# A change to a kernel

A Trainium2 kernel in Tile. Each change is traced through the code before it is run; then its result is given, and at the end why.

## The inputs

From the reference program:

~~~python
D_MODEL = 1024
BATCH = 1
SEQ = 1024
DEPTH = 1
HEAD_DIM = 64
D_MIX = D_MODEL
GDN_HEADS = (D_MIX // 2) // HEAD_DIM
GDN_WIDTH = GDN_HEADS * HEAD_DIM
SWA_Q_HEADS = (D_MIX - GDN_WIDTH) // HEAD_DIM
SWA_KV_HEADS = 2
SWA_GROUP = SWA_Q_HEADS // SWA_KV_HEADS
SWA_WIDTH = SWA_Q_HEADS * HEAD_DIM
SWA_KV_WIDTH = SWA_KV_HEADS * HEAD_DIM
WINDOW = 128
CONV_WIDTH = 4
CHUNK = 64
D_FF = ((8 * D_MODEL // 3 + 255) // 256) * 256
PROJ_WIDTH = 4 * GDN_WIDTH + 2 * GDN_HEADS + SWA_WIDTH + 2 * SWA_KV_WIDTH
EPS = 1e-6
kernel_name = 'hymba_gdn_swa_adaln'
_drawn_inputs = setup_inputs
def setup_inputs(seed: int = 0) -> dict:
    key = jax.random.key(seed)
    ks = jax.random.split(key, 20)
    f32 = jnp.float32
    nrm = lambda k, shape, scale: jax.random.normal(k, shape, f32) * scale
    gain = lambda k, shape: 1.0 + 0.1 * jax.random.normal(k, shape, f32)
    a_init = jax.random.uniform(ks[6], (DEPTH, GDN_HEADS), f32, 1.0, 16.0)
    dt = jnp.exp(jax.random.uniform(ks[7], (DEPTH, GDN_HEADS), f32, np.log(1e-3), np.log(1e-1)))
    return {
        'x': nrm(ks[0], (BATCH, SEQ, D_MODEL), 1.0),
        'c': nrm(ks[1], (BATCH, D_MODEL), 1.0),
        'w_ada': nrm(ks[2], (DEPTH, D_MODEL, 6 * D_MODEL), D_MODEL ** -0.5),
        'b_ada': nrm(ks[3], (DEPTH, 6 * D_MODEL), 0.1),
        'norm1_w': gain(ks[4], (DEPTH, D_MODEL)),
        'w_in': nrm(ks[5], (DEPTH, D_MODEL, PROJ_WIDTH), D_MODEL ** -0.5),
        'conv_w': nrm(ks[8], (DEPTH, CONV_WIDTH, 1, 3 * GDN_WIDTH), CONV_WIDTH ** -0.5),
        'a_log': jnp.log(a_init),
        'dt_bias': dt + jnp.log(-jnp.expm1(-dt)),
        'gdn_norm_w': gain(ks[9], (DEPTH, HEAD_DIM)),
        'q_norm_w': gain(ks[10], (DEPTH, HEAD_DIM)),
        'k_norm_w': gain(ks[11], (DEPTH, HEAD_DIM)),
        'sinks': nrm(ks[12], (DEPTH, SWA_Q_HEADS), 1.0),
        'w_out': nrm(ks[13], (DEPTH, D_MIX, D_MODEL), D_MIX ** -0.5),
        'norm2_w': gain(ks[14], (DEPTH, D_MODEL)),
        'w_gate': nrm(ks[15], (DEPTH, D_MODEL, D_FF), D_MODEL ** -0.5),
        'w_up': nrm(ks[16], (DEPTH, D_MODEL, D_FF), D_MODEL ** -0.5),
        'w_down': nrm(ks[17], (DEPTH, D_FF, D_MODEL), D_FF ** -0.5),
    }
def setup_inputs(seed=0):
    import zlib
    import numpy as np
    out = dict(_drawn_inputs(seed))
    spreads = {}
    factors = {'q_norm_w': 5.361, 'k_norm_w': 5.981, 'sinks': 26.984}
    for name, (base, spread) in spreads.items():
        noise = np.random.default_rng([zlib.crc32(name.encode()), seed]).standard_normal(out[name].shape)
        drawn = base * np.exp(spread * noise) if base else spread * noise
        out[name] = __import__('jax').numpy.asarray(drawn.astype(out[name].dtype))
    for name, factor in factors.items():
        out[name] = (out[name] * factor).astype(out[name].dtype)
    return out
~~~

## The kernel

This version passes the check below. Parts that the changes do not touch are left out, as marked.

~~~python
from contextlib import ExitStack
import concourse.bass as bass
import concourse.tile as tile
from concourse import mybir
from concourse.masks import make_identity
from concourse._compat import with_exitstack
F32 = mybir.dt.float32
F32R = mybir.dt.float32r
BF16 = mybir.dt.bfloat16
I32 = mybir.dt.int32
AF = mybir.ActivationFunctionType
ALU = mybir.AluOpType
AX = mybir.AxisListType
PSUM = bass.MemoryType.PSUM
P = 128
T = 1024
TH = 512
D = 1024
KT = D // P
H = 8
HD = 64
# ... lines 22 to 32 stand in the diff
NSK = 272
@with_exitstack
def tile_hybrid_layer(
    ctx: ExitStack,
    tc: tile.TileContext,
    xT: bass.AP,
# ... lines 39 to 44 left out
    wgate: bass.AP,
    wup: bass.AP,
    wdown: bass.AP,
    yT: bass.AP,
):
    nc = tc.nc
    pe, dve, act, pool, sp = nc.tensor, nc.vector, nc.scalar, nc.gpsimd, nc.sync
    cp = ctx.enter_context(tc.tile_pool(name="cp", bufs=1))
    wp = ctx.enter_context(tc.tile_pool(name="wp", bufs=2))
    p8 = ctx.enter_context(tc.tile_pool(name="p8", bufs=4))
# ... lines 55 to 61 stand in the diff
        return p4.tile(list(shape), dt, tag="s4" + tag, name=name, bufs=2)
    def t2(name):
        return cp.tile([P, TH], F32, tag="scr", name=name, bufs=3)
    def bank(tag, name):
        return psp.tile([P, TH], F32, tag=tag, name=name, bufs=P_BUFS[tag])
    cnt = {"warm": 0, "sm": 0, "dense": 0, "all": 0}
    def sm(name, q=None):
# ... lines 69 to 75 stand in the diff
        return bank(t, name)
    def r(ap):
        return ap.bitcast(F32R)
    def bc(ap, shape):
        return ap.broadcast_to(list(shape))
    def half(hf):
        return slice(hf * TH, hf * TH + TH)
# ... lines 83 to 92 left out
    pool.affine_select(out=tribd, in_=onesbd, compare_op=ALU.is_ge, fill=0.0, base=0,
                       pattern=[[1, P]], channel_multiplier=-1)
    cmask = cp.tile([P, HD], F32, name="cmask")
    pool.memset(cmask, 0.0)
    for lo in (0, 64):
        pool.affine_select(out=cmask[lo:lo + 64], in_=cmask[lo:lo + 64], compare_op=ALU.is_ge,
                           fill=NEG, base=0, pattern=[[1, HD]], channel_multiplier=-1)
    xt, done = {}, {}
    def load_x(hf):
        for k in range(KT):
            if k % 2 == 0:
                xt[k // 2, hf] = t4(f"xt{k}_{hf}", (P, 2, TH), tag="abad"[2 * hf + k // 4])
            done["x"] = sp.dma_start(out=xt[k // 2, hf][:, k % 2], in_=xT[k, :, half(hf)])
# ... lines 106 to 108 left out
    sp.dma_start(out=sml, in_=small)
    load_x(0)
    rv = cp.tile([P, 24], F32, name="rv")
    sp.dma_start(out=rv, in_=rowvec.partition_broadcast(P))
# ... lines 113 to 115 left out
    n2w = sml[:, o:o + 8]; o += 8
# ... lines 117 to 124 left out
    def rsqrt(out, x, n, name):
        tmp = cp.tile([P, 3, 32], F32, tag="rsq", name=f"rsq_{name}", bufs=2)
        y, t, hx = (tmp[:, i, 0:n] for i in range(3))
        dve.tensor_scalar(out=y.bitcast(I32), in0=x.bitcast(I32), scalar1=-0.5, scalar2=1597463007.0,
                          op0=ALU.mult, op1=ALU.add)
        dve.tensor_scalar(out=hx, in0=x, scalar1=-0.5, scalar2=None, op0=ALU.mult)
        for i in range(3):
            dve.tensor_tensor(out=t, in0=y, in1=y, op=ALU.mult)
            dve.tensor_tensor(out=t, in0=t, in1=hx, op=ALU.mult)
            last = dve.scalar_tensor_tensor(out=(out if i == 2 else y), in0=t, scalar=1.5, in1=y,
                                            op0=ALU.add, op1=ALU.mult)
        return last
    def split(hi, lo, src, eng):
        act.activation(out=r(hi), in_=src, func=AF.Copy)
        last = eng.tensor_tensor(out=r(lo), in0=src, in1=hi, op=ALU.subtract)
        if eng is pool:
            done["pool"] = last
    def wunit(src, name, kt=KT, eng=None, parts=None, raw=None):
        if parts is None:
            w = wp.tile([P, 2, KT, P], F32, tag="w", name=name)
            parts = w[:, 0], w[:, 1]
        if raw is None:
            raw = wp.tile([P, KT, P], F32, tag="wr", name=name + "r")
        sp.dma_start(out=raw[:, 0:kt], in_=src)
        split(parts[0][:, 0:kt], parts[1][:, 0:kt], raw[:, 0:kt], eng or pool)
        return parts
    def mm3(out, lhs, rhs, first, last):
        pe.matmul(out, lhsT=r(lhs[0]), rhs=r(rhs[0]), start=first, stop=False)
# ... lines 153 to 156 left out
    def unit(ps, w, rhs, nk=KT):
        for k in range(nk):
            mm3(ps, wpart(w, k), rhs(k), k == 0, k == nk - 1)
            if k < nk - 1:
                yield
    def run(gen):
        for _ in gen:
            pass
    modc = cp.tile([P, 48], F32, name="modc")
    a1 = cp.tile([P, KT], F32, name="a1")
    a2 = cp.tile([P, KT], F32, name="a2")
    adat = {}
    act.activation(out=c_col, in_=c_col, func=AF.Silu)
    cb = t4("cb")
    for g in range(2):
        ps = sm(f"ps_c{g}")
# ... lines 173 to 175 left out
    def load_ada(u, tag=None):
        adat[u] = t4(f"ada{u}", tag=tag)
        sp.dma_start(out=adat[u], in_=ada[u])
    def mod_col(u, eng=dve, bias=True):
        w = adat.pop(u)
        if eng is dve:
            dve.tensor_tensor_reduce(out=w, in0=w, in1=cb, scale=1.0, scalar=0.0, op0=ALU.mult, op1=ALU.add,
                                     accum_out=modc[:, u:u + 1])
        else:
            eng.tensor_tensor(out=w, in0=w, in1=cb, op=ALU.mult)
            act.activation(out=w, in_=w, func=AF.Copy, accum_out=modc[:, u:u + 1])
# ... lines 187 to 189 left out
    def ada_some(n, tag, eng=dve):
        for u in range(ada_next[0], ada_next[0] + n):
            if "kd" in done:
                with tc.issue_after(done["kd"].ins):
                    load_ada(u, tag)
            else:
                load_ada(u, tag)
            mod_col(u, eng)
        ada_next[0] += n
    def rstd(ps, name):
        ms = cp.tile([P, 4], F32, tag="ms", name=f"ms_{name}", bufs=2)
        dve.tensor_scalar(out=ms, in0=ps[:, 0:4], scalar1=1.0 / D, scalar2=EPS, op0=ALU.mult, op1=ALU.add)
        rs = cp.tile([P, 4], F32, tag="rs", name=f"rs_{name}", bufs=2)
        rstd_done[name] = rsqrt(rs, ms, 4, name)
        return rs
    def rstd_row(rs, name, q=None):
        pr = sm(f"rowps_{name}", q)
        for i in range(4):
            pe.transpose(out=pr[:, i * P:(i + 1) * P], in_=bc(rs[:, i:i + 1], (P, P)), identity=ident)
        row = t2(f"row_{name}")
        act.activation(out=row, in_=pr, func=AF.Copy)
        return row
    rows, rstd_done = {}, {}
    ht = [p16.tile([P, 2, 2, T], F32, tag="s16", name=f"h{k}") for k in range(4)]
    def h_hl(hf):
        return lambda k: (ht[k // 2][:, k % 2, 0, half(hf)], ht[k // 2][:, k % 2, 1, half(hf)])
    def keep_warm(n):
        ps = sm(f"warm{cnt['warm']}", 3)
        cnt["warm"] += 1
        for _ in range(n):
            pe.transpose(out=ps[:, 0:P], in_=ident, identity=ident)
    def norm1_gen(hf, q):
        ssum = t2(f"ssum1_{hf}")
        act.activation(out=ssum, in_=xs(0, hf), func=AF.Square)
        for k in range(1, KT):
            sq = t2(f"sq{k}_{hf}")
            act.activation(out=sq, in_=xs(k, hf), func=AF.Square)
            dve.tensor_tensor(out=ssum, in0=ssum, in1=sq, op=ALU.add)
        yield
        ps = sm(f"ssps{hf}", q)
        for i in range(4):
            pe.matmul(ps[:, i:i + 1], lhsT=ssum[:, i * P:(i + 1) * P], rhs=ones1, start=True, stop=True)
        rs = rstd(ps, f"n1_{hf}")
        yield
        rows[hf] = rstd_row(rs, f"n1_{hf}", q)
        yield
    def modulate(hi, lo, out, x, row, a, sh, eng):
        if eng is dve:
            done["dve"] = dve.scalar_tensor_tensor(out=out, in0=x, scalar=a, in1=row, op0=ALU.mult, op1=ALU.mult)
            act.activation(out=r(hi), in_=out, func=AF.Identity, bias=sh)
            done["lo"] = dve.scalar_tensor_tensor(out=r(lo), in0=out, scalar=sh, in1=hi, op0=ALU.add, op1=ALU.subtract)
        else:
            done["pool"] = eng.tensor_tensor(out=out, in0=x, in1=row, op=ALU.mult)
# ... lines 243 to 245 left out
    def modulate1(k, hf, row):
        hi, lo = h_hl(hf)(k)
        modulate(hi, lo, xs(k, hf), xs(k, hf), row, a1[:, k:k + 1], modc[:, k:k + 1], dve if (k % 2 == 0 if hf else k in (0, 1, 2, 7)) else pool)
    ktok, vs, abt = None, None, cp.tile([P, NB, 16], F32, name="abt")
    def skv_mm(ps, i, k):
        hi, lo = h_hl(i // 4)(k)
        tk = slice((i % 4) * P, (i % 4) * P + P)
        mm3(ps[:, 0:NSK], (hi[:, tk], lo[:, tk]), (wk_hi[:, k], wk_lo[:, k]), k == 0, k == KT - 1)
    def skv_out(ps, i):
        act.activation(out=abt[:, i], in_=ps[:, 256:272], func=AF.Copy)
        act.activation(out=ktok[:, i], in_=ps[:, 0:128], func=AF.Copy)
        act.activation(out=vs[:, i], in_=ps[:, 128:256], func=AF.Copy)
    tails = cp.tile([P, 12, 3], F32, name="tails")
    kns, kq, vts = {}, {}, {}
    def conv(ps, out, ct, hf):
        w = convw[:, ct * 4:ct * 4 + 4]
        act.activation(out=out, in_=ps, func=AF.Copy, scale=w[:, 3:4])
        for d in (1, 2, 3):
            dve.scalar_tensor_tensor(out=out[:, d:], in0=ps[:, 0:TH - d], scalar=w[:, 3 - d:4 - d], in1=out[:, d:],
                                     op0=ALU.mult, op1=ALU.add)
        if hf == 0:
            dve.tensor_copy(out=tails[:, ct], in_=ps[:, TH - 3:TH])
        else:
            for d in (1, 2, 3):
                dve.scalar_tensor_tensor(out=out[:, 0:d], in0=tails[:, ct, 3 - d:3], scalar=w[:, 3 - d:4 - d],
                                         in1=out[:, 0:d], op0=ALU.mult, op1=ALU.add)
    def key_evac(p, hf, ps):
        if hf == 0:
            kns[p] = t4(f"kn{p}")
# ... lines 275 to 277 left out
    def query_evac(p, hf, ps):
        if hf == 0:
            kq[p] = p8.tile([P, NB, 256], F32, tag="s8", name=f"kq{p}")
        qt = t2(f"qt{p}_{hf}")
        conv(ps, qt, p, hf)
        act.activation(out=kq[p][:, 4 * hf:4 * hf + 4, 64:192], in_=qt.rearrange("p (b c) -> p b c", b=4), func=AF.Silu)
    def value_evac(p, hf, ps):
        if hf == 0:
            vts[p] = t4(f"v{p}")
# ... lines 287 to 289 left out
    ZD = tc.dram_tile([4, P, T], F32, name="ZD")
    def gate_evac(p, hf, ps):
        z = t2(f"z{p}_{hf}")
        act.activation(out=z, in_=ps, func=AF.Silu)
        sp.dma_start(out=ZD[p, :, half(hf)], in_=z)
    qss = {}
    def wquery_evac(p, hf, ps):
        if hf == 0:
            qss[p] = t4(f"qs{p}", tag="c")
# ... lines 299 to 314 stand in the diff
    ATAG = ("ee", "cc", "dd", "ee", "cc", "dd", "ee", "cc")
    START = (("gk", 0), ("gk", 1), ("gq", 0), ("gq", 1))
    def load_pair(k):
        for u, tag in zip((k, k + 8), ATAG[k]):
            load_ada(u, tag)
    def mod_pair(k):
        mod_col(8 + k, bias=False)
        mod_col(k, bias=False)
        dve.scalar_tensor_tensor(out=a1[:, k:k + 1], in0=modc[:, 8 + k:9 + k], scalar=n1w[:, k:k + 1],
                                 in1=pre1[:, k:k + 1], op0=ALU.mult, op1=ALU.add)
        dve.tensor_tensor(out=modc[:, k:k + 1], in0=modc[:, k:k + 1], in1=b_ada[:, k:k + 1], op=ALU.add)
    pre1 = cp.tile([P, KT], F32, name="pre1")
    dve.scalar_tensor_tensor(out=pre1, in0=b_ada[:, 8:16], scalar=1.0, in1=n1w, op0=ALU.add, op1=ALU.mult)
    load_pair(0)
    wg = [wunit(wmain[0], "w_s0")]
    wg.append(wunit(wmain[1], "w_s1"))
    load_pair(1)
    n1 = norm1_gen(0, 0)
    next(n1)
    mod_pair(0)
    keep_warm(24)
    next(n1)
    keep_warm(22)
    next(n1)
    keep_warm(24)
    wk_raw = p8.tile([P, KT, NSK], F32, tag="s8", name="wk_raw")
    wk_lo = p8.tile([P, KT, NSK], F32, tag="s8", name="wk_lo")
    wk_hi = p8.tile([P, KT, NSK], F32, tag="s8", name="wk_hi")
    w8 = p8.tile([P, 2, KT, P], F32, tag="s8", name="w_s2")
    w4 = [t4(f"w_s3{x}", (P, KT, P)) for x in "hl"]
    ktok = t4("ktok", (P, NB, P))
    vs = t4("vs", (P, NB, P))
    ps_u = [bank(t, f"ps_{kind}{p}_0") for t, (kind, p) in zip(("u", "sw", "u", "sw"), START)]
    ps_s = [sm(f"ps_skv{i}", i) for i in range(3)]
    def start_mm(u, k):
        if u < 4:
            mm3(ps_u[u], wpart(wg[u], k), h_hl(0)(k), k == 0, k == KT - 1)
# ... lines 352 to 356 left out
    w_raw = t4("w_s2r", (P, KT, P))
    for k in range(KT):
        if k + 2 < KT:
            load_pair(k + 2)
        if k == 0:
            sp.dma_start(out=w_raw, in_=wmain[4])
        if k == 2:
            sp.dma_start(out=wk_raw, in_=wskv)
# ... lines 365 to 370 left out
        with tc.issue_after(done["pool"].ins):
            if k == 0:
                split(w8[:, 0], w8[:, 1], w_raw, pool)
                wg.append((w8[:, 0], w8[:, 1]))
            if k == 1:
                wg.append(wunit(wmain[5], "w_s3", parts=w4))
            if k in (3, 4):
                ks_ = slice(4 * k - 12, 4 * k - 8)
                split(wk_hi[:, ks_], wk_lo[:, ks_], wk_raw[:, ks_], pool)
        if k == KT - 1:
            next(n1)
            next(n1)
# ... lines 383 to 387 left out
        if new is not None:
# ... lines 389 to 391 left out
    with tc.issue_after(done["x"].ins):
        w_2 = [wunit(wmain[2], "w_gk2"), wunit(wmain[6], "w_gq2")]
    next(n1)
    for u, (kind, p) in enumerate(START):
        EVAC[kind](p, 0, ps_u[u])
        if u == 1:
            for k in range(KT):
# ... lines 399 to 402 left out
    def skv_unit(i):
        ps = dbank(f"ps_skv{i}")
        for k in range(KT):
            skv_mm(ps, i, k)
            if k < KT - 1:
                yield
        skv_out(ps, i)
        yield
    def chain(*gens):
        for g in gens:
            yield from g
    def tok(name):
        return cp.tile([P, H, NB], F32, name=name)
# ... lines 416 to 421 left out
    def token_gen():
        tsc = t4("tsc", (P, 16, H, NB), tag="a")
# ... lines 424 to 468 left out
        sp.dma_start(out=Rd, in_=drow[64:128])
# ... lines 470 to 473 left out
    def load_row(q, p, name):
        row = t4(name, tag="e")
# ... lines 476 to 483 left out
    def tok_sumsq(src, out, name, q=(None, None), copy=None):
        for g in range(2):
# ... lines 486 to 488 left out
            sq = t2(f"sq_{name}{g}")
# ... lines 490 to 494 left out
    def scale_rows(x, src, name, q=(None, None)):
# ... lines 496 to 505 left out
    def pair_stats(p):
# ... lines 507 to 525 left out
        fk = cp.tile([P, 2, NB], F32, tag="fk", name=f"fk{p}", bufs=2)
        dve.tensor_tensor(out=fk, in0=rn[:, 0:2], in1=ed[:, 2 * p:2 * p + 2], op=ALU.mult)
        pool.tensor_tensor(out=kd, in0=kd, in1=bc(fk.rearrange("p j b -> p b j").unsqueeze(3), (P, NB, 2, HD)), op=ALU.mult)
        done["kd"] = sp.dma_start(out=KD[:, :, p * P:(p + 1) * P].rearrange("b s x -> s b x"), in_=kd.rearrange("p b j d -> p b (j d)"))
        return rn
    def pair_rows(p, rn):
# ... lines 532 to 534 left out
        s8 = lambda ap: ap.rearrange("p (b s c) -> p b s c", b=NB, s=2)
        dve.tensor_tensor(out=kq[p].rearrange("p b (s c) -> p b s c", s=4)[:, :, 0:4:3], in0=s8(kn), in1=s8(nb_row),
                          op=ALU.mult)
    def pair_products(p):
        kn, kb, ee = kns.pop(p), kq.pop(p), ees.pop(p)
        for g in range(2):
            aq = t4(f"aq{p}{g}", (P, 2, 4, 2, HD), tag="c")
            for j in range(2):
                ps = sm(f"psA{p}{g}{j}")
                pv = ps.rearrange("p (b x c) -> p b x c", b=4, x=2)
                js = slice(j * 64, j * 64 + 64)
                for i in range(4):
                    for par in range(2):
                        b = 4 * g + i
                        t0 = b * P + par * 64
                        pe.matmul(pv[par * 64:par * 64 + 64, i], lhsT=kn[js, t0:t0 + 64],
                                  rhs=kb[js, b, par * P:par * P + P], start=True, stop=True)
                dve.tensor_tensor(out=aq[:, j], in0=pv,
                                  in1=bc(ee[:, j, 4 * g:4 * g + 4].unsqueeze(2), (P, 4, 2, HD)), op=ALU.mult)
                sp.dma_start(out=AQ[2 * p + j, 4 * g:4 * g + 4].rearrange("b s x c -> s b (x c)"),
# ... lines 555 to 557 left out
        eg8 = eg_row.rearrange("p (s c) -> p s c", c=HD).unsqueeze(2)
        pool.tensor_tensor(out=kb8, in0=kb8, in1=bc(eg8, (P, 16, 2, HD)), op=ALU.mult)
        sp.dma_start(out=KQ[:, :, p].rearrange("b s x -> s b x"), in_=kb)
    def pair_gen(p):
        rn = pair_stats(p)
        yield
        pair_rows(p, rn)
        yield
        pair_products(p)
        yield
    XT = tc.dram_tile([P, 2, 32, 32], F32, name="XT")
    XN = tc.dram_tile([P, 32, 32], F32, name="XN")
    def solve():
        lanes = [t4(f"lanes{g}", (P, 32, 32), tag="e") for g in range(2)]
        AQv = AQ.rearrange("h b (par g r) x c -> par g (h b) r x c", par=2, g=2)
        for g in range(2):
            for par in range(2):
                sp.dma_start(out=lanes[g][par * 64:par * 64 + 64], in_=AQv[par, g][:, :, par, g * 32:(g + 1) * 32])
        tmp = t2("soltmp")
        for i in range(1, 31):
            n = i * (31 - i)
            tv = [tmp[:, g * 256:g * 256 + n].rearrange("p (k r) -> p k r", k=i) for g in range(2)]
            for g, L in enumerate(lanes):
                dve.tensor_tensor(out=tv[g], in0=bc(L[:, i, i + 1:32].unsqueeze(1), (P, i, 31 - i)),
                                  in1=bc(L[:, 0:i, i:i + 1], (P, i, 31 - i)), op=ALU.mult)
            for g, L in enumerate(lanes):
                dve.tensor_tensor(out=L[:, 0:i, i + 1:32], in0=L[:, 0:i, i + 1:32], in1=tv[g], op=ALU.add)
        for g in range(2):
            dve.memset(lanes[g].rearrange("p a b -> p (a b)")[:, 0:1024:33], 1.0)
        xn_ = t4("xnat", (P, 32, 32), tag="a")
        dve.tensor_copy(out=xn_, in_=lanes[0].rearrange("p a b -> p b a"))
        for g in range(2):
            sp.dma_start(out=XT[:, g], in_=lanes[g])
        sp.dma_start(out=XN, in_=xn_)
    def value_gen(p):
        vt = vts.pop(p)
        bv = t4(f"bv{p}", (P, NB, 2, HD), tag="b")
        for g in range(2):
            pt = sm(f"pt_v{p}{g}")
# ... lines 597 to 599 left out
            dve.tensor_tensor(out=bv[:, 4 * g:4 * g + 4], in0=pt.rearrange("p (b j d) -> p b j d", b=4, j=2),
                              in1=bc(beta[:, 2 * p:2 * p + 2, 4 * g:4 * g + 4].rearrange("p j b -> p b j").unsqueeze(3),
                                     (P, 4, 2, HD)), op=ALU.mult)
        sp.dma_start(out=BV[:, :, p * P:(p + 1) * P].rearrange("b s x -> s b x"), in_=bv.rearrange("p b j d -> p b (j d)"))
        yield
# ... lines 605 to 607 left out
    def key_gen():
        sqk = t4("sqk", (P, 16, HD), tag="c")
# ... lines 610 to 612 left out
        dve.tensor_reduce(out=ssk, in_=sqk, axis=AX.X, op=ALU.add)
        dve.tensor_scalar(out=ssk, in0=ssk, scalar1=HD * EPS, scalar2=None, op0=ALU.add)
# ... lines 615 to 617 left out
        for v in range(2):
            ks.append(p8.tile([P, 2, T], F32, tag="s8", name=f"ks{v}"))
            kdp = t4(f"kdp{v}", (P, NB, 2, HD), tag="c")
            for dup in range(2):
                pool.tensor_tensor(out=kdp[:, :, dup], in0=ktok[:, :, v * HD:(v + 1) * HD],
                                   in1=bc(rnk3[:, :, v:v + 1], (P, NB, HD)), op=ALU.mult)
            yield
            for g in range(2):
                ps = sm(f"ps_kd{v}{g}")
# ... lines 627 to 629 left out
                                 in_=kdp[:, b].rearrange("p u d -> p (u d)"), identity=ident)
                act.activation(out=r(ks[v][:, 0, half(g)]), in_=ps, func=AF.Copy, scale=wqk)
                dve.scalar_tensor_tensor(out=r(ks[v][:, 1, half(g)]), in0=ps, scalar=wqk, in1=ks[v][:, 0, half(g)],
                                         op0=ALU.mult, op1=ALU.subtract)
        yield
    PAIRS = [pair_gen(p) for p in range(4)]
# ... lines 636 to 643 stand in the diff
    def val(p):
        run(value_gen(p))
    for i in range(12):
        fill(6)
        with tc.issue_after(h_done[0].ins), tc.issue_after(h_done[1].ins):
            ada_some(1, "bcde"[2 * i % 4], pool)
            ada_some(1, "bcde"[(2 * i + 1) % 4])
    next(token)
    p0, p1, p2, p3 = PAIRS
    for n, visit in ((16, token), (4, token), (4, p2), (8, p0), (12, p2), (8, p0), (6, p2), (4, p1), (4, p0), (12, p1),
                     (8, p3), (6, p1), (10, p3), (12, p3)):
        fill(n)
        with tc.high_priority():
            next(visit)
    with tc.high_priority():
        solve()
    QS = tc.dram_tile([2, 4, P, T], F32R, name="QS")
    def wquery_gen(p):
        q = qss.pop(p)
        st = cp.tile([P, 2, NB], F32, tag="stq", name=f"stq{p}", bufs=2)
        tok_sumsq(lambda b: q[:, b * P:(b + 1) * P], st, f"sq{p}", (2, 3))
        for j in range(2):
            dve.tensor_scalar(out=st[:, j], in0=st[:, j], scalar1=HD * EPS, scalar2=SLOPE(2 * p + j) ** 2,
                              op0=ALU.add, op1=ALU.mult)
        rn = cp.tile([P, 2, NB], F32, tag="rnq_", name=f"rnq{p}", bufs=2)
        rsqrt(rn.rearrange("p a b -> p (a b)"), st.rearrange("p a b -> p (a b)"), 16, f"s{p}")
        yield
        scale_rows(q, rn, f"s{p}", (2, 3))
        qh, ql = (t4(f"q{x}{p}", tag="d") for x in "hl")
# ... lines 673 to 676 left out
        yield
# ... lines 678 to 682 left out
    pool.affine_select(out=base, in_=base, compare_op=ALU.is_ge, fill=NEG, base=P, pattern=[[-1, 256]], channel_multiplier=1)
    pool.affine_select(out=base, in_=base, compare_op=ALU.is_gt, fill=NEG, base=0, pattern=[[1, 256]], channel_multiplier=-1)
    slopes = cp.tile([P, H], F32, name="slopes")
    for g in range(2):
        for n in range(4):
            pool.memset(slopes[:, 4 * g + n:4 * g + n + 1], SLOPE(4 * g + 2 * (n % 2) + n // 2))
    queries = [wquery_gen(p) for p in range(4)]
    q0, q1, q2, q3 = queries
# ... lines 691 to 697 stand in the diff
            ada_some(8, "b", pool)
    dve.scalar_tensor_tensor(out=a2, in0=modc[:, 32:40], scalar=1.0, in1=n2w, op0=ALU.add, op1=ALU.mult)
    mixed = {}
    def mixed_tile(grp, hf):
# ... lines 702 to 711 stand in the diff
    XTv = XT.rearrange("(q h b) g r c -> q b g r h c", q=2, h=H)
    XNv = XN.rearrange("(q h b) r c -> q b r h c", q=2, h=H)
    rvt = t4("rvt", (P, 2, 512))
    txs = []
    for i in range(2):
        tx = t4(f"tx{i}", (P, H, P), tag="b")
# ... lines 718 to 720 left out
    def merge(b):
        aqb = t4(f"aqb{b}", (P, H, 2, HD), tag="a")
        sp.dma_start(out=aqb, in_=AQ[:, b].rearrange("h p x c -> p h x c"))
        tx = txs[b % 2]
        for par in range(2):
            r0 = par * 64
            for g in range(2):
                sp.dma_start(out=tx[r0 + g * 32:r0 + g * 32 + 32, :, g * 32:g * 32 + 32], in_=XTv[par, b, g])
            sp.dma_start(out=tx[r0:r0 + 32, :, 64:96], in_=XNv[par, b])
        yield
        ps = sm(f"psm{b}", 2)
# ... lines 732 to 741 left out
        yield
        ps = sm(f"psn{b}", 2)
# ... lines 744 to 754 left out
        yield
    blk = {}
    def scan_chunk(c):
        b, par = c // 2, c % 2
        if par == 0:
            kvq = p8.tile([P, 4, 512], F32, tag="s8", name=f"kvq{b}")
            sp.dma_start(out=kvq[:, 0], in_=KD[b])
            sp.dma_start(out=kvq[:, 1], in_=BV[b])
            kqb = kvq[:, 2:4].rearrange("p a (i x) -> p (a i) x", i=2)
            sp.dma_start(out=kqb, in_=KQ[b])
            zon = t4(f"zon{b}", (P, 2, 4, P), tag="e")
            blk[b] = kvq, kqb, zon, sm(f"po{b}", 0)
        aqb, tx = mg[b]
        kv, kqb, zon, po = blk[b]
        on = zon[:, 1].rearrange("p a t -> p (a t)")
        rs = slice(par * 64, par * 64 + 64)
        os_ = slice(64 - par * 64, 128 - par * 64)
        s0, s1 = S[c % 2], S[(c + 1) % 2]
        pk = sm(f"pk{c}", 1)
        for p in range(4):
            pe.matmul(pk[:, p * P:(p + 1) * P], lhsT=kqb[:, p, par * P:par * P + P], rhs=s0[:, p], start=True, stop=True)
        dve.tensor_tensor(out=rvt[rs, 0], in0=pk[rs], in1=kv[rs, 1], op=ALU.add)
        act.activation(out=on[os_], in_=pk[os_], func=AF.Copy)
        yield
        pt = sm(f"ptr{c}", 1)
        for h in range(H):
            hs = slice(h * HD, h * HD + HD)
            pe.matmul(pt[rs, hs], lhsT=tx[rs, h, 0:64], rhs=rvt[rs, 0, hs], start=True, stop=True)
        act.activation(out=rvt[rs, 1], in_=pt[rs], func=AF.Copy)
        yield
        if c < 15:
            pd = sm(f"pd{c}", 1)
            for h in range(H):
                hs = slice(h * HD, h * HD + HD)
                j = h % 2
                pe.matmul(pd[j * 64:j * 64 + 64, (h // 2) * HD:(h // 2) * HD + HD], lhsT=kv[rs, 0, hs],
                          rhs=rvt[rs, 1, hs], start=True, stop=True)
            for j in range(2):
                js = slice(j * 64, j * 64 + 64)
                pool.tensor_tensor(out=s1[js, :, js], in0=s0[js, :, js],
                                   in1=bc(decbc[js, :, c:c + 1], (64, 4, HD)), op=ALU.mult)
                dve.tensor_tensor(out=s1[js, :, js], in0=s1[js, :, js],
                                  in1=pd[js, 0:256].rearrange("p (q e) -> p q e", q=4), op=ALU.add)
        for h in range(H):
            hs = slice(h * HD, h * HD + HD)
            pe.matmul(po[os_, hs], lhsT=aqb[rs, h, 1 - par], rhs=rvt[rs, 1, hs], start=True, stop=True)
# ... lines 801 to 807 stand in the diff
        act.activation(out=sq, in_=on, func=AF.Square)
        so = cp.tile([P, H], F32, tag="so", name=f"so{b}", bufs=2)
        dve.tensor_reduce(out=so, in_=sq.rearrange("p (h d) -> p h d", h=H), axis=AX.X, op=ALU.add)
        rq = rnq[:, :, :, b].rearrange("p a j -> p (a j)")
        t1 = cp.tile([P, H], F32, tag="t1", name=f"t1_{b}", bufs=2)
        dve.tensor_tensor(out=t1, in0=rq, in1=rq, op=ALU.mult)
        dve.scalar_tensor_tensor(out=so, in0=so, scalar=1.0 / HD, in1=t1, op0=ALU.mult, op1=ALU.mult)
        dve.tensor_scalar(out=so, in0=so, scalar1=HD * EPS, scalar2=None, op0=ALU.add)
        fo = cp.tile([P, H], F32, tag="fo", name=f"fo{b}", bufs=2)
        rsqrt(fo, so, H, f"o{b}")
        dve.tensor_tensor(out=fo, in0=fo, in1=rq, op=ALU.mult)
# ... lines 819 to 824 stand in the diff
        p4_, z4 = (ap.rearrange("p a (s c) -> p a s c", s=2) for ap in (pt.rearrange("p (a t) -> p a t", a=4), z))
        for s in range(2):
            dve.scalar_tensor_tensor(out=z4[:, :, s], in0=p4_[:, :, 1 - s], scalar=gdnw, in1=z4[:, :, s],
# ... lines 828 to 834 stand in the diff
        if g == 0:
            qb = qbt[b] = t4(f"qb{b}", (P, H, P), dt=F32R)
            for x in range(2):
                pool.dma_start(out=qb[x * 64:x * 64 + 64],
                               in_=QS[x, :, :, b * P:(b + 1) * P].rearrange("q (j d) t -> d (q j) t", j=2))
        qb = qbt[b]
        s = sT[b, g] = t4(f"s{b}{g}", (P, 4, 256), tag="c")
        st = cp.tile([P, 6, 4], F32, tag="sst", name=f"sst{b}{g}", bufs=3)
        mx, m, e, nm, den, rec = (st[:, i] for i in range(6))
        for j in range(2):
            if j:
                yield
            ps = bank("sw", f"psS{b}{g}{j}").rearrange("p (a k) -> p a k", a=2)
            for i in range(2):
                for x in range(2):
                    pe.matmul(ps[:, i, 0:nk], lhsT=qb[:, 4 * g + 2 * i + j], rhs=r(ks[g][:, x, k0:k0 + nk]),
                              start=(x == 0), stop=(x == 1))
            for i in range(2):
                n = 2 * j + i
                dve.tensor_tensor_reduce(out=s[:, n, 0:nk], in0=ps[:, i, 0:nk], in1=base[:, 256 - nk:256],
                                         scale=1.0, scalar=NEG, op0=ALU.add, op1=ALU.max, accum_out=mx[:, n:n + 1])
        sk = sink_r[:, 4 * g:4 * g + 4].rearrange("p (i j) -> p j i", j=2)
        v2 = lambda a: a.rearrange("p (j i) -> p j i", j=2)
        dve.tensor_tensor(out=mx, in0=mx, in1=slopes[:, 4 * g:4 * g + 4], op=ALU.mult)
        dve.tensor_tensor(out=v2(m), in0=v2(mx), in1=sk, op=ALU.max)
        dve.tensor_scalar(out=nm, in0=m, scalar1=-1.0, scalar2=None, op0=ALU.mult)
        dve.tensor_tensor(out=v2(e), in0=sk, in1=v2(m), op=ALU.subtract)
# ... lines 862 to 865 left out
        dve.tensor_tensor(out=den, in0=den, in1=e, op=ALU.add)
        dve.reciprocal(out=rec, in_=den)
        pool.tensor_tensor(out=s[:, 0:2, 0:nk], in0=s[:, 0:2, 0:nk], in1=bc(rec[:, 0:2].unsqueeze(2), (P, 2, nk)), op=ALU.mult)
        for n in (2, 3):
            act.activation(out=s[:, n, 0:nk], in_=s[:, n, 0:nk], func=AF.Copy, scale=rec[:, n:n + 1])
        yield
    pTs = {}
    def swa_t(b, g):
# ... lines 874 to 880 stand in the diff
                act.activation(out=pT[:, x], in_=pp, func=AF.Copy)
            else:
                dve.tensor_copy(out=pT[:, x], in_=pp)
            yield
    def swa_o(b, g):
# ... lines 886 to 900 stand in the diff
        seq = [(b, g) for b in range(NB) for g in range(2)]
        for i in range(len(seq) + 2):
            if i < len(seq):
                yield from swa_a(*seq[i])
            if i >= 2:
                yield from swa_o(*seq[i - 2])
            if 1 <= i <= len(seq):
                yield from swa_t(*seq[i - 1])
    x1p, ssum2 = {}, {}
    h2 = [None] * KT
    def x1(dt, hf):
        return x1p[dt // 2, hf][:, dt % 2]
    def out_proj(hf):
        for dt in range(KT):
            w = wunit(wout[dt], f"w_o{hf}{dt}")
            ps = dbank(f"ps_o{hf}{dt}", ("u",) if hf == 0 else ("u", "sw"))
            yield from unit(ps, w, lambda k: (mixed[k // 4, hf][:, k % 4, 0], mixed[k // 4, hf][:, k % 4, 1]))
            if dt % 2 == 0:
                x1p[dt // 2, hf] = t4(f"x1_{hf}{dt}", (P, 2, TH), tag="e" if hf and dt >= 4 else None)
            x = x1(dt, hf)
            sp.dma_start(out=x, in_=xT[dt, :, half(hf)])
            dve.scalar_tensor_tensor(out=x, in0=ps, scalar=modc[:, 16 + dt:17 + dt], in1=x, op0=ALU.mult, op1=ALU.add)
# ... lines 923 to 925 left out
            else:
                sq = t2(f"sqx{hf}{dt}")
                act.activation(out=sq, in_=x, func=AF.Square)
                dve.tensor_tensor(out=ssum2[hf], in0=ssum2[hf], in1=sq, op=ALU.add)
            yield
    def h2_hl(hf):
        return lambda k: (h2[k][0][:, half(hf)], h2[k][1][:, half(hf)])
    def norm2_gen(hf):
        ps = sm(f"ssps2{hf}")
        for i in range(4):
            pe.matmul(ps[:, i:i + 1], lhsT=ssum2[hf][:, i * P:(i + 1) * P], rhs=ones1, start=True, stop=True)
        rs = rstd(ps, f"n2{hf}")
        yield
        row = rstd_row(rs, f"n2{hf}")
        for k in range(KT):
            if h2[k] is None:
                if k < 4:
                    h8 = p8.tile([P, 2, T], F32, tag="s8", name=f"h2_{k}")
                    h2[k] = h8[:, 0], h8[:, 1]
                else:
                    h2[k] = [t4(f"h2{x}{k}", tag="abcd"[k - 4]) for x in "hl"]
            hi, lo = h2_hl(hf)(k)
            a, sh = a2[:, k:k + 1], modc[:, 24 + k:25 + k]
            modulate(hi, lo, t2(f"xn2_{hf}{k}"), x1(k, hf), row, a, sh, (dve, pool)[k % 2])
        yield
    swa, out0 = swa_gen(), out_proj(0)
    paced = {"swa": 0, "out": 0}
    def pace(name, gen, n):
        while paced[name] < n:
# ... lines 955 to 964 stand in the diff
            mgen = merge(b + 1)
            next(mgen)
        if c % 2 == 0 and b:
            ogen = scan_out(b - 1)
            next(ogen)
        hooks = scan_chunk(c)
        for hook in range(3):
# ... lines 972 to 986 stand in the diff
    next(ogen)
    run(swa)
    run(out0)
    out1, n2 = out_proj(1), norm2_gen(0)
    for _ in range(4):
        next(out1)
    next(n2)
    for _ in range(6):
        next(out1)
# ... lines 996 to 1002 stand in the diff
        for f in range(f0, f0 + n):
            w = [wunit(src[f], f"w_{x}{f}") for src, x in ((wgate, "g"), (wup, "u"))]
            if (f - f0) % 2 == 0:
                at = p16.tile([P, 2, 2, T], F32, tag="s16", name=f"act{f}")
            acts[f] = at[:, (f - f0) % 2]
            pss = {}
            if f == 0:
                for i in range(2):
                    pss[i, 0] = dbank(f"ps_{'gu'[i]}{f}_0", ALL, "all")
                    run(unit(pss[i, 0], w[i], h2_hl(0)))
                    next(n2)
                for i in range(2):
                    pss[i, 1] = dbank(f"ps_{'gu'[i]}{f}_1", ALL, "all")
                gens = [unit(pss[i, 1], w[i], h2_hl(1)) for i in range(2)]
                for _ in range(KT):
                    for g in gens:
                        next(g, None)
            else:
                for i in range(2):
                    for hf in range(2):
                        pss[i, hf] = dbank(f"ps_{'gu'[i]}{f}_{hf}", ALL, "all")
                        run(unit(pss[i, hf], w[i], h2_hl(hf)))
            for hf in range(2):
                av = t2(f"av{f}_{hf}")
                act.activation(out=av, in_=pss[0, hf], func=AF.Silu)
                dve.tensor_tensor(out=av, in0=pss[1, hf], in1=av, op=ALU.mult)
                split(acts[f][:, 0, half(hf)], acts[f][:, 1, half(hf)], av, dve)
        for dt in range(KT):
            w = wunit(wdown[dt, :, f0:f0 + n], f"w_d{ci}{dt}", kt=n)
            for hf in range(2):
                ps = dbank(f"ps_d{ci}{dt}_{hf}", ALL, "all")
                run(unit(ps, w, lambda k: (acts[f0 + k][:, 0, half(hf)], acts[f0 + k][:, 1, half(hf)]), n))
                x = x1(dt, hf)
                dve.scalar_tensor_tensor(out=x, in0=ps, scalar=modc[:, 40 + dt:41 + dt], in1=x, op0=ALU.mult, op1=ALU.add)
                if ci == len(FF_CHUNKS) - 1:
                    sp.dma_start(out=yT[dt, :, half(hf)], in_=x)
        f0 += n
def kernel(**inputs):
# ... lines 1041 to 1043 left out
    from concourse import mybir as _mybir
    from concourse.bass_utils import run_bass_kernel_spmd as _run
# ... lines 1046 to 1055 left out
    parts = {
        "xT": f["x"][0].T.reshape(KT, P, T),
# ... lines 1058 to 1063 left out
        "wskv": _np.concatenate([w_in[:, 2576:2832], w_in[:, 2048:2064]], axis=1).reshape(KT, P, NSK).transpose(1, 0, 2),
        "wout": tiles(f["w_out"][0]),
        "wgate": tiles(f["w_gate"][0]),
        "wup": tiles(f["w_up"][0]),
# ... lines 1068 to 1071 left out
    for name, a in parts.items():
        a = _np.ascontiguousarray(a)
        arrays[f"in_{name}_dram"] = a
        args.append(nc.dram_tensor(f"in_{name}_dram", a.shape, _mybir.dt.from_np(a.dtype), kind="ExternalInput").ap())
    args.append(nc.dram_tensor("out_0_dram", (KT, P, T), _mybir.dt.float32, kind="ExternalOutput").ap())
# ... lines 1077 to 1081 left out
~~~

## The check

Each version is built for the chip and then run in the instruction-level simulator with its race detector on. The run must end, and the outputs must be finite and agree with the reference within bounds. A version can fail by a data race, a semaphore race, a deadlock, NaN or inf, wrong values, a read of memory that it has not written, or a refusal by the build. The simulator fills memory that was never written with NaN and refuses most reads of bytes that still belong to an earlier tile. Tile gives a tile its slot at its first write; tiles of one tag take their slots in the order in which the code first writes them, while other ready work may be reordered; a deadlock over slots is found when the kernel is built. The race detector takes semaphore waits and drains, with what follows from them, as order. Queue order serves between TensorE's matmuls and transposes, except in the row-tile case below; on another engine it does not order a compute instruction's write after an earlier compute instruction's read, whatever the distance. It also counts as data races, when nothing orders them, two engines on one PSUM bank and 32-partition quadrant, reads included; two matmuls from different row tiles of one tiling mode into one bank and quadrant; and two Pool instructions in which different Q7 cores both read or both write the same 16 partitions, the cores being counted from each operand's start partition. A wait on an engine's compute instruction covers its earlier compute instructions. Most reads of SBUF or PSUM bytes last written under another tensor's name are refused, padding included.

## Change 1, to the kernel above

~~~diff
--- before.py
+++ after.py
@@ -22,11 +22,12 @@
 NB = T // P
 FF = 2816
 FF_CHUNKS = (6, 6, 6, 4)
-PRE = 8
-GATE_HOOKS = 11
-SWA_FROM = 5
-SWA_HOOKS = 36
-OUT_FROM = 29
+PRELUDE = ((12, "q2"), (6, "m"), (4, "m"), (4, "m"))
+GATE_HOOKS = 15
+GATE_FILL = 4
+SWA_FROM = 8
+SWA_HOOKS = 35
+OUT_FROM = 31
 EPS = 1e-6
 NEG = -1.0e30
 SMALL = 123
@@ -55,7 +56,7 @@
     p16 = ctx.enter_context(tc.tile_pool(name="p16", bufs=4))
     p4 = ctx.enter_context(tc.tile_pool(name="p4", bufs=6))
     psp = ctx.enter_context(tc.tile_pool(name="psp", bufs=1, space=PSUM))
-    P_BUFS = {"u": 2, "sw": 2, "q0": 1, "q1": 1, "q2": 1, "q3": 1}
+    P_BUFS = {"u": 2, "sw": 2, "q0": 1, "q1": 1, "qq": 2}
     def t4(name, shape=(P, T), tag=None, dt=F32):
         if tag is None:
             return p4.tile(list(shape), dt, tag="s4", name=name)
@@ -69,7 +70,7 @@
         if q is None:
             q = cnt["sm"] % 4
             cnt["sm"] += 1
-        return bank(f"q{q}", name)
+        return bank(("q0", "q1", "qq", "qq")[q], name)
     def dbank(name, tags=("u", "sw"), key="dense"):
         t = tags[cnt[key] % len(tags)]
         cnt[key] += 1
@@ -299,16 +300,16 @@
         act.activation(out=qss[p][:, half(hf)], in_=ps, func=AF.Copy)
     BASE = {"gk": 0, "gq": 4, "gv": 8, "gz": 12, "sq": 16}
     EVAC = {"gk": key_evac, "gq": query_evac, "gv": value_evac, "gz": gate_evac, "sq": wquery_evac}
-    def two_units(kinds):
+    def two_units(kinds, tags):
         w = [wunit(wmain[BASE[kind] + p], f"w_{kind}{p}") for kind, p in kinds]
         for hf in range(2):
             for i, (kind, p) in enumerate(kinds):
-                yield from proj(kind, p, (hf,), w[i])
-    def proj(kind, p, halves=(0, 1), w=None):
+                yield from proj(kind, p, (hf,), w[i], tags)
+    def proj(kind, p, halves=(0, 1), w=None, tags=("u", "sw")):
         if w is None:
             w = wunit(wmain[BASE[kind] + p], f"w_{kind}{p}_{halves[0]}")
         for hf in halves:
-            ps = dbank(f"ps_{kind}{p}_{hf}")
+            ps = dbank(f"ps_{kind}{p}_{hf}", tags)
             yield from unit(ps, w, h_hl(hf))
             EVAC[kind](p, hf, ps)
             yield
@@ -636,8 +637,8 @@
     token, keys = token_gen(), key_gen()
     dense = chain(skv_unit(3), *(proj(kind, 2, (hf,), w_2[i]) for hf in range(2) for i, kind in enumerate(("gk", "gq"))), *(skv_unit(i) for i in range(4, NB)), proj("gk", 0, (1,)), proj("gq", 0, (1,)),
                   proj("gk", 1, (1,)), proj("gq", 1, (1,)), proj("gk", 3), proj("gq", 3),
-                  *(proj("gv", p) for p in range(4)), *(proj("sq", p) for p in range(4)), proj("gz", 0), proj("gz", 1),
-                  two_units((("gz", 2), ("gz", 3))))
+                  *(proj("gv", p) for p in range(4)), *(proj("sq", p) for p in range(4)), proj("gz", 0, tags=("u",)), proj("gz", 1, tags=("u",)),
+                  two_units((("gz", 2), ("gz", 3)), ("u",)))
     def fill(n):
         for _ in range(n):
             next(dense, None)
@@ -691,7 +692,7 @@
     values = [value_gen(p) for p in range(4)]
     v0, v1, v2, v3 = values
     for n, visit in ((2, v0), (2, keys), (2, v1), (6, v2), (2, keys), (6, v3), (4, keys), (6, q0), (12, q0), (4, q1), (12, q1),
-                     (4, q2), (12, q2), (4, q3), (12, q3)):
+                     (4, q2)):
         fill(n)
         next(visit)
         if visit is v3:
@@ -702,10 +703,10 @@
         if (grp, hf) not in mixed:
             mixed[grp, hf] = p16.tile([P, 4, 2, TH], F32, tag="s16", name=f"mix{grp}_{hf}")
         return mixed[grp, hf]
-    def put_mixed(grp, b, src, eng):
+    def put_mixed(grp, b, src, eng, blks=slice(0, 4)):
         m = mixed_tile(grp, b // 4)
         bs = slice((b % 4) * P, (b % 4) * P + P)
-        split(m[:, :, 0, bs], m[:, :, 1, bs], src, eng)
+        split(m[:, blks, 0, bs], m[:, blks, 1, bs], src, eng)
     S = [cp.tile([P, 4, P], F32, name=f"S{i}") for i in range(2)]
     for s_ in S:
         pool.memset(s_, 0.0)
@@ -801,7 +802,6 @@
         yield
     def scan_out(b):
         zon, po = blk.pop(b)[2:4]
-        sp.dma_start(out=zon[:, 0], in_=ZD[:, :, b * P:(b + 1) * P].rearrange("q p t -> p q t"))
         z, on = zon[:, 0], zon[:, 1].rearrange("p a t -> p (a t)")
         dve.tensor_tensor(out=on, in0=on, in1=po, op=ALU.add)
         sq = t2(f"sqo{b}")
@@ -819,6 +819,8 @@
         on3 = on.rearrange("p (h d) -> p h d", h=H)
         pool.tensor_tensor(out=on3, in0=on3, in1=bc(fo.unsqueeze(2), (P, H, HD)), op=ALU.mult)
         yield
+        sp.dma_start(out=zon[:, 0], in_=ZD[:, :, b * P:(b + 1) * P].rearrange("q p t -> p q t"))
+        yield
         pt = sm(f"pot{b}", 2)
         for p in range(4):
             pe.transpose(out=pt[:, p * P:(p + 1) * P], in_=on[:, p * P:(p + 1) * P], identity=ident)
@@ -828,7 +830,7 @@
                                      op0=ALU.mult, op1=ALU.mult)
         put_mixed(0, b, z, pool)
         yield
-    qbt, sT, pso = {}, {}, {}
+    qbt, sT = {}, {}
     def swa_a(b, g):
         nk = P if b == 0 else 2 * P
         k0 = 0 if b == 0 else (b - 1) * P
@@ -874,7 +876,7 @@
         s = sT.pop((b, g))
         pT = pTs[b, g] = t4(f"pT{b}{g}", (P, 2, 4, P), tag="d")
         for x in range(1 if b == 0 else 2):
-            pp = bank("sw", f"psT{b}{g}{x}").rearrange("p (n q) -> p n q", n=4)
+            pp = sm(f"psT{b}{g}{x}", 2).rearrange("p (n q) -> p n q", n=4)
             for n in range(4):
                 pe.transpose(out=pp[:, n], in_=s[:, n, x * P:(x + 1) * P], identity=ident)
             if x == 0:
@@ -886,15 +888,13 @@
         nx = 1 if b == 0 else 2
         blk0 = 0 if b == 0 else b - 1
         pT = pTs.pop((b, g))
-        if g == 0:
-            pso[b] = sm(f"psO{b}", 3)
+        ps = sm(f"psO{b}{g}", 2)
         for j in range(2):
             js = slice(j * 64, j * 64 + 64)
             for x in range(nx):
-                pe.matmul(pso[b][js, g * 256:(g + 1) * 256], lhsT=vs[:, blk0 + x, g * HD:(g + 1) * HD],
+                pe.matmul(ps[js, 0:256], lhsT=vs[:, blk0 + x, g * HD:(g + 1) * HD],
                           rhs=pT[:, x, 2 * j:2 * j + 2], start=(x == 0), stop=(x == nx - 1))
-        if g == 1:
-            put_mixed(1, b, pso.pop(b).rearrange("p (a t) -> p a t", a=4), dve)
+        put_mixed(1, b, ps[:, 0:256].rearrange("p (a t) -> p a t", a=2), dve, slice(2 * g, 2 * g + 2))
         yield
     mg = {}
     def swa_gen():
@@ -955,10 +955,9 @@
             next(gen, None)
             paced[name] += 1
     first = merge(0)
-    for _ in range(3):
-        fill(4)
-        next(first)
-    fill(PRE)
+    for n, visit in PRELUDE:
+        fill(n)
+        next({"m": first, "q2": q2, "q3": q3}[visit])
     for c in range(2 * NB):
         b = c // 2
         if c % 2 == 0 and b + 1 < NB:
@@ -972,15 +971,18 @@
             next(hooks)
             at = 3 * c + hook
             if at < GATE_HOOKS:
-                fill(3)
+                fill(GATE_FILL)
+            if at in (1, 4):
+                next(q3)
             pace("swa", swa, 80 * (at - SWA_FROM) // SWA_HOOKS)
             pace("out", out0, 2 * (at - OUT_FROM))
             if c % 2 == 1 and b + 1 < NB and hook < 2:
                 next(mgen)
-            if c % 2 == 0 and b and hook == 2:
+            if b and (c % 2 == 0 and hook == 2 or c % 2 == 1 and hook == 1):
                 next(ogen)
     run(hooks)
     ogen = scan_out(NB - 1)
+    next(ogen)
     next(ogen)
     for _ in range(3):
         next(out0, None)
@@ -996,7 +998,7 @@
     next(n2)
     run(out1)
     n2 = norm2_gen(1)
-    ALL = ("u", "sw", "q0", "q1", "u", "sw", "q2", "q3")
+    ALL = ("u", "sw", "q0", "q1", "u", "sw", "qq", "qq")
     acts = {}
     f0 = 0
     for ci, n in enumerate(FF_CHUNKS):
~~~

### Trace

1. The hunks in order.
 - Constants: `PRE` gives way to `PRELUDE`. `GATE_HOOKS` goes from 11 to 15, with 4 fills per hook instead of 3. `SWA_FROM`, `SWA_HOOKS` and `OUT_FROM` shift.
 - `P_BUFS` and `sm`: PSUM tags q2 and q3 become one tag `qq` with 2 buffers.
 - `two_units` and `proj` take `tags`, and the gate units use only "u".
 - The value/query visit list loses its last three entries.
 - `put_mixed` gains `blks`.
 - `scan_out`: the ZD load moves after the first yield and gets its own yield.
 - `swa_t` takes `sm(...,2)` instead of "sw". `swa_o` takes one `qq` bank per group instead of `pso[b]`.
 - Scan loop: the prelude visits q2, q3 is visited at hooks 1 and 4, and `ogen` is advanced twice per block inside the hooks.
 - `ALL` names qq twice.

2. PSUM total. u 2 + sw 2 + q0 1 + q1 1 + qq 2 = 8 banks, each tile being [128, 512] fp32 = 2 KiB. The Trainium skill's PSUM page gives 8 banks of 2 KiB per partition, so this fits exactly.

3. Is any holder of a `qq` bank kept while others need two more? `ps_skv2` holds one bank through the start loop. `sm(.., 3)` users such as `keep_warm` come and go on the other. In the scan, `po{b}` is on q0 and `pk`, `ptr`, `pd` are on q1, so qq carries psm, psn, pot, psT and psO. In the printed parts, pot and psO are evacuated within their own step, and psT is copied out in its own trip of the loop. The evacuations of psm and psn are left out. No printed pair of holders waits on the other.

4. `swa_o` columns. Before, group g wrote `g*256:(g+1)*256` and the whole bank was viewed as a=4, so g owned blocks 2g and 2g+1. Now `ps[:, 0:256]` with a=2 goes to `slice(2*g, 2*g + 2)`. `m[:, blks, 0, bs]` is [128, 2, 128], equal to the source. The two j halves write partitions 0-63 and 64-127, and both are written before `split`. The reader engines are ACT and DVE, which the PSUM page lets read PSUM. `split` with `dve` takes one PSUM input (`src`) and one SBUF input (`hi`), which is legal.

5. Count of `dense`. `unit` yields 7 times for 8 k's, then the evacuation and one more yield follow, so each unit and half costs 8 nexts. In order:
 - skv3: 1 unit.
 - gk2/gq2: 4, reaching 5.
 - skv4..7: 4, reaching 9.
 - gk0, gq0, gk1, gq1 second halves: 4, reaching 13.
 - gk3, gq3: 4, reaching 17.
 - gv: 8, reaching 25.
 - sq: 8, reaching 33.
 - gz0: 35. gz1: 37.
 - `two_units` hf 0: gz2 is unit 38 and gz3 is unit 39. Then hf 1 gives 40 and 41.
 
 The total is 328 nexts. gz3 half 0 reaches its `gate_evac` on next number 39*8 = 312.

6. Count of fills. The ada loop gives 12*6 = 72. The pair visits are 16+4+4+8+12+8+6+4+4+12+8+6+10+12 = 114, reaching 186. The shortened value/query list is 2+2+2+6+2+6+4+6+12+4+12+4 = 62, reaching 248.

7. Is that count right, given that some lines are left out? The first visit to q0 falls at 186+30 = 216 = 27*8, exactly the end of sq0. q1 falls at 232 = 29*8, the end of sq1. q2 falls at 248 = 31*8, the end of sq2. In the old list q3 fell at 264 = 33*8, the end of sq3. Four exact hits agree with the count and leave no room for a hidden fill before them.

8. q2 and q3 after the move. PRELUDE fills 12 (260) and then takes q2's second step. It then fills 6, 4 and 4 around the three merge steps, reaching 274. sq3 ended at 264, so `qss.pop(3)` at hook 1 finds a complete tile. q3's second step, at hook 4, is where its QS part belongs; those writing lines (673-676) are left out. The pace formula gives 80*(9-8)//35 = 2, so the first `swa_a` runs at hook 9, after q3. This place closes in program order.

9. Tag "c" with two slots. qs3 is first written during the fill of 12, when qs2 is live. qs1 was finished with q1's second step at 248-4 = 244. The slot is available; `s` tiles come only at hook 9. This place also closes.

10. Where does the ZD load now stand? `scan_out(0)` is created at c=2, and its first `next` runs only the `po` part. The second `next` issues `sp.dma_start(out=zon[:, 0], in_=ZD[:, :, b * P:(b + 1) * P]...)`. For b=1 the condition `c % 2 == 0 and hook == 2` makes that at = 3*2+2 = 8. Within this hook the fill comes first: `if at < GATE_HOOKS: fill(GATE_FILL)`.

11. Fills done by then: hooks 0..8 are nine fills of 4 = 36, and 274+36 = 310. The load for block 0 takes ZD[0..3, :, 0:128]. gz0, gz1 (296) and gz2 half 0 (304) have been stored. gz3 half 0 needs 312, so after 310 it stands at 6 of 8 steps. Its `sp.dma_start(out=ZD[p, :, half(hf)], in_=z)` with p=3, hf=0 is written in the code only during hook 9's fill.

12. Did the earlier schedule avoid this? Its total before the scan was 276 + 12 + 8 = 296. The load stood at the start of c=2 after six fills of 3, giving 314, which is past 312. The two-step margin became a two-step deficit.

13. Can Tile repair the order? It traces dependencies as the code is written, from the tile's access history. The load precedes the store, so the pair becomes a write after a read: the store waits for the load, never the reverse. ZD[3, :, 0:128] has no other printed writer and no earlier user of that name. The load therefore reads 128x128 floats of DRAM that were never written, which the simulator fills with NaN. On any schedule these bytes are unwritten when read.

14. Remaining reads. `scan_out(1)` loads at c=4, hook 2, at = 14: 274+60 = 334 exceeds 328, so every gate is stored, half 1 included. `ogen` has three yields. One `next` at c even, one at hook 2 and one at odd hook 1 finish it. The tail has the extra `next(ogen)`, giving three as well. `ALL` names only existing tags.

15. `out0` on "u": its first step comes at hook 32, long after `dense` ended at hook 13. The weight slots and u banks do not overlap with the gates.

16. Weighing. The only fault found is the block-0 gate load, two dense steps before the gz3 half-0 store. It is certain, because program order fixes it. If the DMA read itself were let through, NaN would enter `z4` and the mixed tile, but the unwritten read is met first. The forecast is a read of never-written DRAM.

Verdict before the run: it reads memory that it has not written, or goes out of bounds (chance of passing: 4 in 100).

### Result

The version produced NaN or inf.

~~~text
NonfiniteError: ZD_137 has 16384 nan elements, 25%
~~~

## Trying a fix

Steps 10 to 13 found it: `ZD_137` is the `ZD` tile. Its 16384 nan elements are 128 partitions by 128 columns, gate p=3 of four in block 0's load, hence 25%. At least two dense steps must come earlier; the prelude supplies four, restoring the old 314.

~~~diff
--- before.py
+++ after.py
@@ -23,5 +23,5 @@
 FF = 2816
 FF_CHUNKS = (6, 6, 6, 4)
-PRELUDE = ((12, "q2"), (6, "m"), (4, "m"), (4, "m"))
+PRELUDE = ((12, "q2"), (6, "m"), (4, "m"), (8, "m"))
 GATE_HOOKS = 15
 GATE_FILL = 4
~~~

The prelude now ends at 278 and hook 8 at 314, past the store at 312, so block 0's load follows all its writers in code. Block 1's load comes at hook 14, after dense has ended. Banks, tags and visits are unchanged, and the gates stay on "u". The build already passed its slot check. What remains is a race or wrong value that the NaN hid, in the new `qq` traffic or the left-out merge lines. Chance of passing: 88 in 100.

The patched version passed the check.

The run confirms that the patched version passes, so the bytes that block 0's load needs are now written first. It does not prove the unpatched hunks singly, and the patched version was not run on a chip. The patch cures the fault. It gives up four of the 54 `dense` steps left for the scan hooks. By the same count `GATE_FILL = 5` would also put the store before the load, at 274 + 45 = 319; that version was not run.

## Why change 1 failed

Tile takes dependencies in the order in which the code writes the accesses. A DRAM load written before a store becomes a read that the store waits for; nothing makes it wait for that store. Before the change only the count of fills ahead of the load protected these lines, by two steps.

A chip would meet the fault too: the code orders the load first, so it takes whatever that DRAM held.

The trace in hindsight. Step 11 decides the case, with 310 against 312, and steps 10, 12 and 13 hold with it. The check reports the NaN in `ZD` itself, so the NaN in `z4` that step 16 considers was not reached.

The two runs bound the fills counted in steps 6 and 7. Only a count from 304 to 311 by hook 8 leaves exactly one tile missing, and four more steps were enough, so the count lay between 308 and 311.

Step 3 rested on left-out evacuations and step 8 on left-out QS lines. Step 3's list of what `qq` carries in the scan is incomplete: `q3` is visited at hooks 1 and 4, and its `tok_sumsq` and `scale_rows` calls are given `(2, 3)`, which `sm` maps to `qq`. The failing version was built, so its slots closed, but its run ended before the outputs could be compared; the patched version passed with the same `qq` banks and the same visits to `q2` and `q3`, which bears both out for that version.

To carry over. When fill counts or a DRAM load move in a kernel whose generators interleave by step, count the producer's steps up to the first load and check that its last needed store is already written: Tile orders only in the order written.
